# A change to a kernel

A Trainium2 kernel in Tile for eight cores. Each change is traced through the code before it is run; then its result is given, and at the end why.

## The inputs

From the reference program:

~~~python
D_MODEL = 1024
BATCH = 1
SEQ = 256
DEPTH = 1
CHUNK = 64
Q_BLOCK = 128
RWKV_WIDTH = D_MODEL // 2
RWKV_HEAD = 64
RWKV_HEADS = RWKV_WIDTH // RWKV_HEAD
DECAY_LORA = 64
AAA_LORA = 64
GATE_LORA = 128
DIFF_WIDTH = D_MODEL - RWKV_WIDTH
DIFF_HEAD = 64
DIFF_HEADS = DIFF_WIDTH // (2 * DIFF_HEAD)
MEM_LEN = 256
XATTN_HEADS = 4
XATTN_HEAD = D_MODEL // XATTN_HEADS
N_EXPERTS = 32
TOP_K = 4
D_FF = D_MODEL
SWIGLU_LIMIT = 7.0
SWIGLU_ALPHA = 1.702
MOE_BLOCK = 256
NORM_EPS = 1e-5
GN_EPS = 64e-5
RWKV_COL_SIZES = (RWKV_WIDTH, RWKV_WIDTH, RWKV_WIDTH, DECAY_LORA, AAA_LORA, GATE_LORA)
SHIFT_COLS = sum(RWKV_COL_SIZES)
IN_COLS = SHIFT_COLS + 3 * DIFF_WIDTH
kernel_name = "hybrid_rwkv7_diffattn_moe_block"
~~~

The reference program's inputs, by name, type and shape, before any split over the cores:

~~~text
x: bfloat16 [1, 256, 1024]
mem: bfloat16 [1, 256, 1024]
norm1_g: bfloat16 [1, 1024]
w_in: bfloat16 [1, 1024, 3328]
mu_shift: bfloat16 [1, 1792]
w0: bfloat16 [1, 512]
w2: bfloat16 [1, 64, 512]
a0: bfloat16 [1, 512]
a2: bfloat16 [1, 64, 512]
g2: bfloat16 [1, 128, 512]
k_k: bfloat16 [1, 512]
k_a: bfloat16 [1, 512]
r_k: bfloat16 [1, 8, 64]
lnx_g: bfloat16 [1, 512]
lnx_b: bfloat16 [1, 512]
lam_q1: bfloat16 [1, 64]
lam_k1: bfloat16 [1, 64]
lam_q2: bfloat16 [1, 64]
lam_k2: bfloat16 [1, 64]
subln_g: bfloat16 [1, 128]
w_out: bfloat16 [1, 1024, 1024]
norm2_g: bfloat16 [1, 1024]
mem_norm_g: bfloat16 [1, 1024]
wq_x: bfloat16 [1, 1024, 1024]
wkv_x: bfloat16 [1, 1024, 2048]
wo_x: bfloat16 [1, 1024, 1024]
norm3_g: bfloat16 [1, 1024]
router_w: bfloat16 [1, 1024, 32]
router_b: bfloat16 [1, 32]
moe_w1: bfloat16 [1, 32, 1024, 2048]
moe_b1: bfloat16 [1, 32, 2048]
moe_w2: bfloat16 [1, 32, 1024, 1024]
moe_b2: bfloat16 [1, 32, 1024]
final_g: bfloat16 [1024]
~~~

## The kernel

This version passes the check below. Parts that the changes do not touch are left out, as marked.

~~~python
import math
import ml_dtypes
import numpy as np
import concourse.bass as bass
from concourse import mybir
F32 = mybir.dt.float32
BF = mybir.dt.bfloat16
F16 = mybir.dt.float16
FR = mybir.dt.float32r
ACT = mybir.ActivationFunctionType
ALU = mybir.AluOpType
AX = mybir.AxisListType
G8 = [list(range(8))]
# ... lines 14 to 35 left out
def const_table():
    cols, off = [], {}
# ... lines 38 to 41 left out
        off[name] = (sum(c.shape[1] for c in cols), a.shape[1])
# ... lines 43 to 45 left out
    same = lambda n: (r // n) == (c // n)
# ... lines 47 to 71 left out
    add("jrep", (np.arange(4)[:, None] == (c // 32)).astype(np.float32))
    add("iota", np.tile(np.where(np.arange(64) < CAP, np.arange(64) + 1, -1000)[None, :], (128, 1)))
    add("own", (r // 16) == np.arange(8)[None, :])
    e4 = np.zeros((4, 4, 64))
    for e in range(4):
        e4[e, e] = 1
    add("e4", e4.reshape(4, 256))
    return np.concatenate(cols, 1), off
def kernel(tc, ins, outs):
    nc = tc.nc
    out = outs[0]
    V, S, P, T = nc.vector, nc.scalar, nc.gpsimd, nc.tensor
# ... lines 84 to 93 left out
    with (
        tc.tile_pool(name="keep", bufs=1) as kp,
        tc.tile_pool(name="w", bufs=4) as wp,
        tc.tile_pool(name="psA", bufs=5, space=bass.MemoryType.PSUM) as psA,
        tc.tile_pool(name="psB", bufs=3, space=bass.MemoryType.PSUM) as psB,
    ):
        def pa(shape=(128, 512), dt=F32, name="pa"):
            return psA.tile(list(shape), dt, name=name, tag="pa")
        def pb(shape=(128, 512), dt=F32, name="pb"):
            return psB.tile(list(shape), dt, name=name, tag="pb")
        kp0 = kp
        cstB = kp.tile([128, ctab.shape[1] - nsp], BF, name="cstB")
        def C(name, p0=0, p1=128):
            o, w = coff[name]
            return cstA[p0:p1, o : o + w] if o < nsp else cstB[p0:p1, o - nsp : o - nsp + w]
        pool_p1 = tc.tile_pool(name="p1", bufs=1)
        p1 = pool_p1.__enter__()
        cstA = p1.tile([128, nsp], BF, name="cstA")
        lda, ldp = nc.scalar.dma_start, nc.gpsimd.dma_start
        chain = []
        def gate(d, src):
            tc.add_manual_dep(
                d.ins, src.ins.name,
                mybir.DependencyInfo(mybir.DependencyClass.Sync, mybir.DependencyReason.DATA), reason="issue order",
            )
        def ld(depth=4, /, **kw):
            d = nc.sync.dma_start(**kw)
            if len(chain) >= depth:
                gate(d, chain[-depth])
            chain.append(d)
# ... lines 124 to 130 left out
        xt = kp.tile([128, 2, 1024], BF, name="xt")
        x = ins["x"]
        itab = kp.tile([128, 256], F16, name="itab_s")
        i16 = itab[:, 0:128]
        g1b = p1.tile([128, 1024], BF, name="g1b", tag="gain")
# ... lines 136 to 140 left out
        wA = p1.tile([128, 8, 832], BF, name="wA")
        pid2 = pid_sp // 2
        def ldw(dst, n, src, depth=4):
            ld(depth, out=wA[:, :, dst : dst + n], in_=win[:, :, bass.ds(src, n)])
# ... lines 145 to 149 left out
        lora = p1.tile([128, 2, 64], BF, name="lora")
        colb = kp.tile([128, 12], BF, name="colb")
        colc = kp.tile([128, 2], BF, name="colc")
# ... lines 153 to 164 left out
        for i, n in enumerate(("w2", "a2")):
# ... lines 166 to 170 left out
        g2w = p1.tile([128, 64], BF, name="g2w")
        ldp(out=colc[:, 0:1], in_=col(mu[1664:1792]))
        ldp(out=g2w[:], in_=ins["g2"][0])
        lamt = p1.tile([128, 4, 64], BF, name="lamt")
        for i, n in enumerate(["lam_q1", "lam_k1", "lam_q2", "lam_k2"]):
# ... lines 176 to 178 left out
        pool_pm = tc.tile_pool(name="pm", bufs=1, side="right")
        pm = pool_pm.__enter__()
        memt = pm.tile([128, 2, 1024], BF, name="memt")
        ld(out=memt[:], in_=ins["mem"][0].rearrange("(b p) f -> p b f", p=128))
        gmb = pm.tile([128, 1024], BF, name="gmb")
        ld(out=gmb[:], in_=ins["mem_norm_g"][0:1, :].partition_broadcast(128)[:, 0, :])
        wkv = ins["wkv_x"][0].rearrange("(k p) f -> p k f", p=128)
        wk = pm.tile([128, 8, 256], BF, name="wk")
        wv = pm.tile([128, 8, 256], BF, name="wv")
        ld(out=wk[:], in_=wkv[:, :, bass.ds(pid2 * 256, 256)])
        ld(out=wv[:], in_=wkv[:, :, bass.ds(pid2 * 256 + 1024, 256)])
        wout = p1.tile([128, 1024], BF, name="wout")
        ld(out=wout[0:64, :], in_=ins["w_out"][0, bass.ds(pid_sp * 64, 64), :])
        ld(out=wout[64:128, :], in_=ins["w_out"][0, bass.ds(pid_sp * 64 + 512, 64), :])
        wo = pm.tile([128, 2, 512], BF, name="wo")
        ld(out=wo[:], in_=ins["wo_x"][0].rearrange("(k p) f -> p k f", p=128))
        wq = kp.tile([128, 8, 256], BF, name="wq")
        ld(out=wq[:], in_=ins["wq_x"][0].rearrange("(k p) f -> p k f", p=128))
        g4 = pm.tile([4, 3, 256], BF, name="g4")
        for i, v in enumerate([ins["norm2_g"][0], ins["norm3_g"][0], ins["final_g"][:]]):
            lds(out=g4[:, i, :], in_=v.rearrange("(j f) -> j f", j=4))
        rw = kp.tile([128, 8, 32], BF, name="rw")
        lds(out=rw[:], in_=ins["router_w"][0].rearrange("(k p) f -> p k f", p=128))
        rbb = kp.tile([128, 32], BF, name="rbb")
        lds(out=rbb[:], in_=ins["router_b"][0:1, :].partition_broadcast(128)[:, 0, :])
        b1t = kp.tile([4, 2048], BF, name="b1t")
        lds(out=b1t[:], in_=ins["moe_b1"][0])
        b2t = kp.tile([4, 1024], BF, name="b2t")
        lds(out=b2t[:], in_=ins["moe_b2"][0])
        wunits = {}
        w1d, w2d = ins["moe_w1"][0], ins["moe_w2"][0]
        def load_unit(pool, key, tag, after=()):
            e, kind = key
            t = pool.tile([128, 8, 1024], BF, name=f"wu{e}{kind}", tag=tag)
            if kind == "g":
                src = w1d[e, :, 0:1024]
            elif kind == "l":
                src = w1d[e, :, 1024:2048]
            else:
                src = w2d[e]
            src = src.rearrange("(k p) f -> p k f", p=128)
            for q in range(8):
                if kind == "w":
# ... lines 222 to 224 left out
                d = ld(4, out=t[:, ks, cs], in_=src[:, ks, cs])
                if q < len(after) and after[q] is not None:
                    gate(d, after[q])
            wunits[key] = t
        order = []
        for kinds in (("g", "l"), ("w",)):
            for pr in range(2):
                order += [(e, kd_) for kd_ in kinds for e in (2 * pr, 2 * pr + 1)]
        for key in order[:4]:
            load_unit(wp, key, "wu")
        rsn = [0]
        def rsqrt(out, xin, n, eps=None, floor=None):
            rsn[0] += 1
            nm = f"rq{rsn[0]}"
            ta = kp.tile([128, n], F32, name=nm + "a")
            tb = kp.tile([128, n], F32, name=nm + "b")
            tp = kp.tile([128, n], F32, name=nm + "p")
            tx = kp.tile([128, n], F32, name=nm + "x")
            a, b, p, xx = ta[:], tb[:], tp[:], tx[:]
            if eps is not None:
# ... lines 245 to 249 left out
            )
            if n == 1:
                V.scalar_tensor_tensor(b, a, xx, a, op0=ALU.mult, op1=ALU.mult)
                V.tensor_scalar(p, b, 0.375, -1.25, op0=ALU.mult, op1=ALU.add)
                V.tensor_scalar(p, p, b, 1.875, op0=ALU.mult, op1=ALU.add)
                V.tensor_tensor(out, p, a, op=ALU.mult)
            else:
                V.tensor_tensor(b, a, a, op=ALU.mult)
                V.tensor_tensor(b, b, xx, op=ALU.mult)
                V.tensor_scalar(p, b, 0.375, -1.25, op0=ALU.mult, op1=ALU.add)
                V.tensor_tensor(p, p, b, op=ALU.mult)
# ... lines 261 to 267 stand in the diff
            xgs = []
            for b in range(2):
                xg = p1.tile([128, 1024], F16, name=nm + f"xg{b}", tag=f"xg{b}")
                mul.tensor_tensor(xg[:], src[:, b, :], gain[:], op=ALU.mult)
                xgs.append(xg)
            for b in range(2):
                xg = xgs[b]
                sq = p1.tile([128, 1024], BF, name=nm + "sq", tag="nsq")
# ... lines 276 to 282 stand in the diff
                S.copy(dst[:, 4:8, o : o + 128], ptv[:, 4:8, :])
            rsqrt(rs[:], ss[:], 2, eps=1e-5)
            for b in range(2):
                V.tensor_scalar(dg[:, b, :], i16, rs[:, b : b + 1], None, op0=ALU.mult)
            def bcast():
                ps = pb((128, 256), name=nm + "rb")
                T.matmul(ps[:], lhsT=onef[:], rhs=dg[:].rearrange("p a t -> p (a t)"), start=True, stop=True)
                return ps
            return rs, bcast
        xT1 = p1.tile([128, 8, 257], F16, name="xT1")
        V.memset(xT1[:, :, 0:1], 0.0)
        xrs, xrb = stats_T(xt, g1b, xT1, 1, "x", V, p1)
        def proj2m(c0s, name):
            ps = pa((128, len(c0s), 129), name=name)
            for i, c0 in enumerate(c0s):
                for k in range(8):
                    for h in range(2):
                        T.matmul(
                            ps[64 * h : 64 * h + 64, i, :], lhsT=wA[:, k, c0 : c0 + 64],
                            rhs=xT1[:, k, 128 * h : 128 * h + 129],
                            start=(k == 0), stop=(k == 7), tile_position=(0, 64 * h), skip_group_check=True,
# ... lines 304 to 312 left out
        def shift(t, i, m, name):
            a = p1.tile([128, 128], F32, name=name + "a", tag="sha", bufs=2)
            o = p1.tile([128, 128], F16, name=name)
            S.activation(a[:], t[:, i, 1:129], ACT.Copy, scale=omu[:, m : m + 1])
# ... lines 317 to 322 left out
        pdup = pb((128, 12), name="pdup")
# ... lines 324 to 331 left out
        S.copy(rsH[64:128, :], xrb[64:128, 127:256])
# ... lines 333 to 341 left out
        P.tensor_copy(blk[:], C("blk"))
        k_ = shift(proj2e(pk, "pk"), 0, 1, "k")
        S.copy(rsF[:, 1:257], xrb[:])
        sqk = p1.tile([128, 128], FR, name="sqk")
        S.activation(sqk[:], k_[:], ACT.Square, scale=cf[:, 7:8])
# ... lines 347 to 350 left out
        S.activation(thw[:], wd_[:], ACT.Tanh)
        plw = pa((128, 2, 128), name="plw")
        for i, src in enumerate((thw, ad_)):
            for h in range(2):
                hs = slice(64 * h, 64 * h + 64)
                plw_i = T.matmul(
                    plw[hs, i, :], lhsT=lora[hs, i, :], rhs=src[hs, :], start=True, stop=True,
                    tile_position=(64 * h, 64 * h), skip_group_check=True,
                )
        pss = pa((128, 2), name="pss")
# ... lines 361 to 364 left out
        for h in range(2):
            V.tensor_scalar(dgk[:, h, :], i16, inv[:, h : h + 1], None, op0=ALU.mult)
        pinv = pa((128, 128), name="pinv")
        for h in range(2):
            T.matmul(
                pinv[64 * h : 64 * h + 64, :], lhsT=onef[:, 0:64], rhs=dgk[:, h, :], start=True, stop=True,
                tile_position=(0, 64 * h), skip_group_check=True,
# ... lines 372 to 376 left out
        S.activation(sg[:, 0, :], plw[:, 0, :], ACT.Tanh, bias=half[:, 0:1], scale=0.5)
        S.activation(sg[:, 1, :], plw[:, 1, :], ACT.Tanh, bias=half[:, 1:2], scale=0.5)
# ... lines 379 to 381 left out
        V.tensor_tensor_scan(sc[:, 0, :], C("reset"), sig, 0.0, op0=ALU.mult, op1=ALU.add)
# ... lines 383 to 385 left out
        S.activation(en[:], sc[:, 0, :], ACT.Exp, scale=KAP)
        S.activation(ep[:], sc[:], ACT.Exp, scale=-KAP)
# ... lines 388 to 402 left out
        P.tensor_copy(F4[:, 0, :], KR[:, 0, :])
        e64 = ep[:, 0, :].rearrange("p (h t) -> p h t", h=2)[:, :, 63:64].to_broadcast([128, 2, 64])
        hv = lambda ap: ap.rearrange("p (h t) -> p h t", h=2)
        P.tensor_tensor(hv(F4[:, 2, :]), hv(Kh[:]), e64, op=ALU.mult)
        P.tensor_tensor(hv(F4[:, 1, :]), hv(Bh[:]), e64, op=ALU.mult)
        gm = p1.tile([128, 2, 4, 128], F16, name="gm")
        N_ = p1.tile([128, 2, 2, 128], F16, name="N1", tag="NN", bufs=2)
# ... lines 410 to 412 left out
        gmask = C("gmask").rearrange("p (o f) -> p o f", o=1)
        for j in range(2):
            js = slice(64 * j, 64 * j + 64)
            Al = pa((128, 128), name="Al")
            T.matmul(Al[:], lhsT=KR[js, 0, :], rhs=Bh[js, :], start=True, stop=True)
            V.tensor_tensor(N_[:, 1, j, :], Al[:], C("n16l"), op=ALU.mult)
            pg = pa((128, 512), name="pg")
# ... lines 420 to 422 left out
            V.tensor_tensor(N_[:, 0, j, :], pg[:, 0:128], C("n16u"), op=ALU.mult)
            Als.append(Al)
            pgs_.append(pg)
            gram_inst = mmi
        man.__exit__(None, None, None)
        Tc = p1.tile([128, 2, 2, 128], F16, name="T1", tag="TT", bufs=2)
        fl3 = lambda t: t[:].rearrange("p a b t -> p (a b) t")
        V.tensor_tensor(fl3(Tc), fl3(N_), bc3(i16, 4), op=ALU.add)
        for j in range(2):
            Al, pg = Als[j], pgs_[j]
            V.tensor_tensor(B1[:, j, :], Al[:], C("b1l"), op=ALU.mult)
            V.tensor_tensor(B2[:, j, :], Al[:], C("b2l"), op=ALU.mult)
# ... lines 435 to 440 left out
        ptk = pa((128, 4, 128), F16, name="ptk")
        for q, src in enumerate((F4[:, 0, :], F4[:, 1, :], F4[:, 2, :], v_[:])):
            T.transpose(ptk[:, q, :], src, i16)
        tk = p1.tile([128, 4, 2, 64], F16, name="tk")
        S.copy(tk[:].rearrange("p q j t -> p q (j t)"), ptk[:])
        tz = p1.tile([128, 2, 2, 64], F16, name="tz")
        V.memset(tz[:], 0.0)
        P.tensor_copy(tz[64:128, 0, :, :], tk[64:128, 1:3, 0, :])
        P.tensor_copy(tz[0:64, 1, :, :], tk[0:64, 1:3, 1, :])
        RH = p1.tile([128, 2, 2, 64], F16, name="RH")
        V.tensor_copy(RH[:, :, 0, :], ptk[:, 0, :].rearrange("p (j t) -> p j t", j=2))
        pav = pa((128, 2, 64), name="pav")
        for j in range(2):
            T.matmul(pav[:, j, :], lhsT=gm[:, j, 2, :], rhs=tk[:, 3, j, :], start=True, stop=True)
        S.copy(RH[:, :, 1, :], pav[:])
        def l2(t, a):
            return t[:, a].rearrange("p b t -> p (b t)")
        for lev in range(3):
            pu, pl = pa((128, 2, 128), name="pnu"), pa((128, 2, 128), name="pnl")
# ... lines 460 to 463 left out
            Nn = p1.tile([128, 2, 2, 128], F16, name=f"N{2 << lev}", tag="NN", bufs=2)
            V.tensor_copy(Nn[:, 0], pu[:])
            S.copy(Nn[:, 1], pl[:])
            N_ = Nn
            pu, pl = pa((128, 2, 128), name="ptu"), pa((128, 2, 128), name="ptl")
            T.matmul(pl[:].rearrange("p b t -> p (b t)"), lhsT=i16, rhs=l2(Tc, 1), start=True, stop=False, skip_group_check=True)
            for j in range(2):
                T.matmul(pl[:, j, :], lhsT=N_[:, 0, j, :], rhs=Tc[:, 1, j, :], start=False, stop=True, skip_group_check=True)
            for j in range(2):
                T.matmul(pu[:, j, :], lhsT=N_[:, 1, j, :], rhs=Tc[:, 0, j, :], start=True, stop=True)
            Tn = p1.tile([128, 2, 2, 128], F16, name=f"T{2 << lev}", tag="TT", bufs=2)
# ... lines 475 to 505 left out
        for j in range(2):
            T.matmul(
                pq[64 * j : 64 * j + 64, :], lhsT=nWG[:, j, 0, :], rhs=gm[:, j, 1, :], start=True, stop=True,
                tile_position=(0, 64 * j), skip_group_check=True,
# ... lines 510 to 512 left out
        for c in (1, 2):
            j = c // 2
            T.matmul(
                pct[64 * j : 64 * j + 64, :], lhsT=nWG[:, j, 0, :], rhs=tz[:, c - 1, 0, :], start=True, stop=True,
                tile_position=(0, 64 * j), skip_group_check=True,
# ... lines 518 to 520 left out
        for c in range(3):
            j, jn = c // 2, (c + 1) // 2
            o = slice(64 * jn, 64 * jn + 64)
            ph = pa((128, 64), name="ph")
# ... lines 525 to 528 left out
            kw = dict(tile_position=(0, 64 * jn), skip_group_check=True)
            T.matmul(ph[o, :], lhsT=tk_, rhs=tk[rs_, 3, j, :], start=True, stop=False, **kw)
            T.matmul(ph[o, :], lhsT=tb_, rhs=nWG[rs_, j, 1, :], start=False, stop=(c == 0), **kw)
            if c > 0:
# ... lines 533 to 537 left out
                T.matmul(
                    ph[o, :], lhsT=ctt[js, :], rhs=H[c], start=False, stop=True,
                    tile_position=(64 * j, 64 * jn), skip_group_check=True,
# ... lines 541 to 548 left out
        pbon = pa((128, 2), name="pbon")
# ... lines 550 to 553 left out
        for j in range(2):
            P.tensor_scalar(bvt[:, j, :], tk[:, 3, j, :], bon[:, j : j + 1], None, op0=ALU.mult)
        pgd = pb((128, 257), name="pgd")
        for k in range(8):
            pgi = T.matmul(pgd[:], lhsT=wA[:, k, 320:448], rhs=xT1[:, k, :], start=(k == 0), stop=(k == 7))
            if k == 0:
                gate(pgi, plw_i)
# ... lines 561 to 564 left out
        def proj(c0, m, name):
            ps = pb((128, 256), name=name)
# ... lines 567 to 569 left out
        ps = proj(448, 128, "pdq")
        for c in range(2):
            S.copy(qz[64 * c : 64 * c + 64, c, :], ps[64 * c : 64 * c + 64, :])
        ps = proj(576, 128, "pdk")
# ... lines 574 to 577 left out
        gate(V.tensor_copy(gdm[:, 0:1], colc[:, 0:1]), plw_i)
        gate(V.tensor_scalar(gdm[:, 1:2], colc[:, 0:1], -1.0, 1.0, op0=ALU.mult, op1=ALU.add), plw_i)
        sln = kp.tile([128, 1], F32, name="sln")
        gate(V.tensor_scalar(sln[64:128, :], colc[64:128, 1:2], 0.8, None, op0=ALU.mult), gram_inst)
        gda = p1.tile([128, 256], F32, name="gda")
        P.tensor_scalar(gda[:], gdt[:, 1:257], gdm[:, 1:2], None, op0=ALU.mult)
        V.scalar_tensor_tensor(gda[:], gdt[:, 0:256], gdm[:, 0:1], gda[:], op0=ALU.mult, op1=ALU.add)
        sgd = p1.tile([128, 256], F16, name="sgd")
        S.activation(sgd[:], gda[:], ACT.Tanh, scale=0.5)
        P.tensor_scalar(sgd[:], sgd[:], 0.5, 0.5, op0=ALU.mult, op1=ALU.add)
        pgg = pb((128, 256), name="pgg")
        T.matmul(pgg[0:64, :], lhsT=g2w[:], rhs=sgd[:], start=True, stop=True)
        gg = p1.tile([64, 256], F32, name="gg")
        S.copy(gg[:], pgg[0:64, :])
# ... lines 592 to 594 left out
        for j in range(2):
            py = pa((128, 64), name=f"py{j}")
            T.matmul(py[:], lhsT=gm[:, j, 3, :], rhs=tk[:, 3, j, :], start=True, stop=False, skip_group_check=True)
            for h in range(2):
# ... lines 599 to 601 left out
                T.matmul(
                    py[64 * h : 64 * h + 64, :], lhsT=QT[64 * j : 64 * j + 64, 64 * h : 64 * h + 64], rhs=H[c],
                    start=False, stop=False, skip_group_check=True, tile_position=(64 * j, 64 * h),
                )
            T.matmul(py[:], lhsT=gm[:, j, 1, :], rhs=nWG[:, j, 1, :], start=False, stop=True, skip_group_check=True)
            pys.append(py)
# ... lines 608 to 612 left out
        pyT = pa((64, 2, 256), F16, name="pyT")
        for j in range(2):
            yn = p1.tile([128, 64], F16, name=f"yn{j}")
            V.tensor_scalar(yn[:], pys[j][:], mv[:, j, 0:1], rsy[:, j : j + 1], op0=ALU.subtract, op1=ALU.mult)
            T.transpose(pyT[:, 1, 128 * j : 128 * j + 128], bvt[:, j, :], i16)
            T.transpose(pyT[:, 0, 128 * j : 128 * j + 128], yn[:], i16)
        o1 = p1.tile([64, 256], F32, name="o1")
        S.activation(o1[:], pyT[:, 0, :], ACT.Identity, scale=cf[0:64, 10:11], bias=cf[0:64, 11:12])
# ... lines 621 to 623 left out
        pvd = pb((128, 2, 128), name="pvd")
# ... lines 625 to 630 left out
        for b in range(2):
            S.activation(vd[:, b, :], pvd[:, b, :], ACT.Copy, scale=xrs[:, b : b + 1])
        lp = p1.tile([128, 2, 64], F32, name="lp")
        lv = lamt[:].rearrange("p (a b) f -> p a b f", b=2)
        gate(V.tensor_tensor(lp[:], lv[:, :, 0, :], lv[:, :, 1, :], op=ALU.mult), gram_inst)
# ... lines 636 to 641 left out
        um = C("umask")
# ... lines 643 to 649 left out
        for i in range(2):
            nk = 128 * (i + 1)
            psc = pb((128, 2, 256), name="psc")
            for c in range(2):
                if i == 1:
                    T.matmul(
                        psc[:, c, 0:128], lhsT=qz[:, c, 128:256], rhs=kd[:, 0:128],
                        start=True, stop=True, skip_group_check=True,
                    )
                T.matmul(
                    psc[:, c, nk - 128 : nk], lhsT=qz[:, c, 128 * i : 128 * i + 128], rhs=kd[:, nk - 128 : nk],
                    start=True, stop=False, skip_group_check=True,
                )
                T.matmul(
                    psc[:, c, nk - 128 : nk], lhsT=um[0:1, 0:128], rhs=um[0:1, 128:256],
                    start=False, stop=True, skip_group_check=True,
                )
            pscs.append(psc)
        for i in range(2):
# ... lines 669 to 675 left out
            for c in range(2):
                S.activation(
                    pe[:, c, 0:nk], psc[:, c, 0:nk], ACT.Exp, bias=mx[:, c : c + 1], scale=dsc[:, 0, i : i + 1],
# ... lines 679 to 687 left out
            pat = pb((128, 256), F16, name="pat")
            for kt in range(i + 1):
                T.transpose(pat[:, 128 * kt : 128 * kt + 128], at[:, 128 * kt : 128 * kt + 128], i16)
            aT = p1.tile([128, 256], F16, name=f"aT{i}")
            S.copy(aT[:, 0:nk], pat[:, 0:nk])
            po = pb((128, 128), name="po")
            for kt in range(i + 1):
                T.matmul(
                    po[:], lhsT=aT[:, 128 * kt : 128 * kt + 128], rhs=vd[:, kt, :], start=(kt == 0), stop=(kt == i)
                )
            od = p1.tile([128, 128], F32, name=f"od{i}")
            V.tensor_copy(od[:], po[:])
            osq = p1.tile([128, 128], F16, name=f"osq{i}")
            S.activation(osq[:], po[:], ACT.Square, scale=128.0**-0.5, accum_out=oss[:, i : i + 1])
            ods.append(od)
        rsqrt(ors[:], oss[:], 2, eps=1e-5)
        pot = pb((128, 256), F16, name="pot")
        for i in range(2):
            on = p1.tile([128, 64], F16, name=f"on{i}")
# ... lines 707 to 721 stand in the diff
        sx = kp.tile([128, 2, 32], BF, name="sx")
        for b in range(2):
            V.tensor_scalar(sx[:, b, :], C(f"sum{b}"), own[:], None, op0=ALU.mult)
        s1 = kp.tile([128, 2, 1024], F16, name="s1")
# ... lines 726 to 736 stand in the diff
        lg = kp.tile([128, 33], F32, name="lg")
        P.memset(lg[:], 0.0)
        lgr = kp.tile([128, 8, 33], F32, name="lgr")
        pool_w2 = tc.tile_pool(name="w2p", bufs=3, reuse_waits="tile")
        wp2 = pool_w2.__enter__()
        pool_p2 = tc.tile_pool(name="p2", bufs=1, reuse_waits="tile")
        kp = pool_p2.__enter__()
        r1 = kp.tile([128, 2, 1024], F16, name="r1")
        def alltoall(dst, src):
            fl = lambda t: (t if isinstance(t, bass.AP) else t[:]).rearrange("p b f -> p (b f)")
            with tc.collective(replica_groups=G8, shared_outs=[fl(dst)], sems=1) as cc:
                (recv,) = cc.sems
                inc = cc.remote_dma_broadcast_einops(
                    fl(dst), fl(src), remote_sem=recv, rearrange="R (S p) f -> S (R p) f"
                )
                cc.wait_inc(recv, inc, acquire=[fl(dst)])
                return cc.last_trigger
        tr1 = alltoall(r1, s1)
        load_unit(wp2, order[4], "wu2")
        p2 = kp
        def row_rs(hsrc, nm):
            sq = p2.tile([128, 256], BF, name=nm + "sq")
            ssf = p2.tile([128, 1], F32, name=nm + "ss")
            S.activation(sq[:], hsrc[:], ACT.Square, accum_out=ssf[:])
            return rs_from(ssf, nm)
        def rs_from(ssf, nm):
            rs = p2.tile([128, 1], F32, name=nm + "rs")
            ps = pa((128, 1), name=nm + "ps")
# ... lines 765 to 767 left out
        bjf = kp0.tile([128, 128], F32, name="bjf")
        P.tensor_copy(bjf[:], C("bj"))
        def sum4(recv, pieces, extra=None):
            ps = pa((128, 256), name="psum4")
            for j in range(4):
                o = ps[32 * j : 32 * j + 32, :]
                mm = [(lh, rh) for lh, rh in pieces(j)]
                for n, (lh, rh) in enumerate(mm):
                    T.matmul(o, lhsT=lh, rhs=rh, start=(n == 0), stop=(n == len(mm) - 1), tile_position=(0, 32 * j))
            return ps
        ph1 = sum4(
            r1,
            lambda j: [(sx[:, b, :], xt[:, b, 256 * j : 256 * j + 256]) for b in range(2)]
            + [(C(f"sum{b}"), r1[:, b, 256 * j : 256 * j + 256]) for b in range(2)],
        )
        h1n = kp.tile([128, 256], F16, name="h1n")
        V.tensor_tensor(h1n[:], ph1[:], gj[:, 0, :], op=ALU.mult)
        h1 = kp.tile([128, 256], F32, name="h1")
        S.copy(h1[:], ph1[:])
        def rowT(src, nm):
            ps = pa((128, 2, 128), F16, name=nm + "p")
            for k in range(2):
                T.transpose(ps[:, k, :], src[:, 128 * k : 128 * k + 128], i16)
            t = kp.tile([128, 2, 128], F16, name=nm)
            V.tensor_copy(t[:], ps[:])
            return t
# ... lines 794 to 805 stand in the diff
        vmT = pm.tile([128, 2, 256], F16, name="vmT")
        def mem_kv():
            for wt, dst in ((wk, kmT), (wv, vmT)):
                for d in range(2):
                    ps = pb((128, 256), name="pkv")
                    for k in range(8):
                        T.matmul(
                            ps[:], lhsT=wt[:, k, 128 * d : 128 * d + 128], rhs=memT[:, k, :], start=(k == 0), stop=(k == 7)
                        )
                    if dst is kmT:
                        V.tensor_tensor(dst[:, d, :], ps[:], rsM[:], op=ALU.mult)
                    else:
                        S.copy(dst[:, d, :], ps[:])
        mem_kv()
        vp = kp0.tile([128, 2, 512], F16, name="vp")
        for kt in range(2):
            ps = pb((128, 512), name="pvp")
            for d in range(2):
                T.matmul(
                    ps[:], lhsT=vmT[:, d, 128 * kt : 128 * kt + 128], rhs=wo[:, d, :], start=(d == 0), stop=(d == 1)
                )
            S.activation(vp[:, kt, :], ps[:], ACT.Copy, scale=mrs[:, kt : kt + 1])
# ... lines 828 to 841 stand in the diff
        qT = kp.tile([128, 2, 256], F16, name="qT")
        for d in range(2):
            ps = pa((128, 256), name="pqx")
            for k in range(8):
                j, blk = k // 2, k % 2
                rv = HT[:, :, blk, j, :].rearrange("p r (b q) -> p b r q", b=2)
                T.matmul(
                    ps[:].rearrange("p (b r q) -> p b r q", b=2, r=8), lhsT=wq[:, k, 128 * d : 128 * d + 128], rhs=rv,
                    start=(k == 0), stop=(k == 7),
                )
            (S.copy if d else V.tensor_copy)(qT[:, d, :], ps[:])
        pxs = pa((128, 2, 256), name="pxs")
# ... lines 854 to 863 left out
        for b in range(2):
            S.activation(
                xe[:, b, :], pxs[:, b, :], ACT.Exp, bias=xm[:, b : b + 1], scale=rsq_[:, 0, b : b + 1], accum_out=xsum[:, b : b + 1]
            )
        V.reciprocal(xsum[:], xsum[:])
        pxt = pb((128, 2, 2, 128), F16, name="pxt")
        for b in range(2):
            for kt in range(2):
                T.transpose(pxt[:, b, kt, :], xe[:, b, 128 * kt : 128 * kt + 128], i16)
# ... lines 873 to 876 left out
        for b in range(2):
            ps = pa((128, 512), name="pxo")
            for kt in range(2):
                T.matmul(ps[:], lhsT=xT[:, b, kt, :], rhs=vp[:, kt, :], start=(kt == 0), stop=(kt == 1))
            if b:
                S.activation(s2[:, b, :], ps[:], ACT.Copy, scale=xsum[:, b : b + 1])
            else:
                V.tensor_scalar(s2[:, b, :], ps[:], xsum[:, b : b + 1], None, op0=ALU.mult)
        tr3 = alltoall(r2, s2)
        load_unit(wp2, order[6], "wu2")
        load_unit(wp3, order[7], "wu3")
        load_unit(wp3, order[8], "wu3")
        ph2 = sum4(
            r2, lambda j: [(C(f"hs{j // 2}{b}"), r2[:, b, 256 * (j % 2) : 256 * (j % 2) + 256]) for b in range(2)]
        )
        V.tensor_tensor(h2[:], ph2[:], h1[:], op=ALU.add)
        h2g = kp.tile([128, 256], F16, name="h2g")
# ... lines 894 to 907 stand in the diff
            j, bk = k // 2, k % 2
# ... lines 909 to 915 stand in the diff
            p2 = kp = mp
            for key in order[9:]:
                load_unit(wp, key, "wu")
            m8 = mp.tile([128, 2, 8], F32, name="m8")
            for b in range(2):
                V.max(m8[:, b, :], lgr[:, b, 0:32])
            lo = lgr[:, 0:2, bass.ds(pid_v * 4, 4)]
            mk = mp.tile([128, 2, 4], BF, name="mk")
            V.tensor_tensor(mk[:], lo, m8[:, :, 3:4].to_broadcast([128, 2, 4]), op=ALU.is_ge)
            ppos = pb((128, 2, 4), name="ppos")
            T.matmul(ppos[:, 0, :], lhsT=C("triu"), rhs=mk[:, 0, :], start=True, stop=True, skip_group_check=True)
            T.matmul(ppos[:, 1, :], lhsT=C("triu"), rhs=mk[:, 1, :], start=True, stop=False, skip_group_check=True)
            T.matmul(ppos[:, 1, :], lhsT=C("ones"), rhs=mk[:, 0, :], start=False, stop=True, skip_group_check=True)
            cnt = mp.tile([128, 1], mybir.dt.int32, name="cnt")
            posm = mp.tile([128, 8], F32, name="posm")
            V.tensor_tensor(
# ... lines 932 to 937 stand in the diff
                for b in range(2):
                    for e in range(4):
                        q = 4 * b + e
                        eng.tensor_scalar(
                            dst[:, q, :], iota, pos[:, q : q + 1], w(b, e), op0=ALU.is_equal, op1=ALU.mult
                        )
            w_rs = lambda b, e: lgr[:, b, 32:33]
            make_sel(sel, posm, w_rs, V)
            xg = mp.tile([128, 8, 256], F16, name="xg")
            sel2 = sel[:].rearrange("p (b e) f -> p b (e f)", b=2)
            def gather():
                for q in range(4):
                    ps = pa((128, 2, 256), name="pxg")
                    for bk in range(2):
                        for b in range(2):
                            T.matmul(
                                ps[:, bk, :], lhsT=r3[:, 2 * q + b, 128 * bk : 128 * bk + 128], rhs=sel2[:, b, :],
                                start=(b == 0), stop=(b == 1),
                            )
                    (S.copy if q % 2 else V.tensor_copy)(xg[:, 2 * q : 2 * q + 2, :], ps[:])
            gather()
            eo = mp.tile([128, 2, 8], F32, name="eo")
            nm8 = mp.tile([128, 2], F32, name="nm8")
            V.tensor_scalar(nm8[:], m8[:, :, 0], -1.0, None, op0=ALU.mult)
            gs = mp.tile([128, 2], F32, name="gs")
            lof = mp.tile([128, 2, 4], F32, name="lof")
# ... lines 964 to 968 left out
            gl = mp.tile([128, 2, 4], F32, name="gl")
# ... lines 970 to 973 left out
            gsel = mp.tile([128, 8, 64], F16, name="gsel")
            glh = mp.tile([128, 2, 4], F32, name="glh")
            V.tensor_scalar(glh[:], gl[:], 0.5, None, op0=ALU.mult)
            w_gl = lambda b, e: glh[:, b, e : e + 1]
            make_sel(gsel, posm, w_gl, P)
            gsT = mp.tile([128, 2, 2, 128], F16, name="gsT")
            def slots_T(dst):
                pgs = pb((128, 2, 2, 128), F16, name="pgs")
                gsf = gsel[:].rearrange("p (b r e) f -> p b r (e f)", b=2, r=2)
                for pr in range(2):
                    for b in range(2):
                        T.transpose(pgs[:, pr, b, :], gsf[:, b, pr, :], i16)
                S.copy(dst[:], pgs[:])
            slots_T(gsT)
            glb = mp.tile([128, 2, 4], F16, name="glb")
            V.tensor_copy(glb[:], gl[:])
            pgl = pb((4, 2, 128), F16, name="pgl")
            for b in range(2):
                T.transpose(pgl[:, b, :], glb[:, b, :], i16)
# ... lines 993 to 999 stand in the diff
                P.memset(t, 0.0)
            rA = [h16(wq[:, 4 * hf : 4 * hf + 4, :].rearrange("p a f -> p (a f)")) for hf in range(2)]
            h3 = kmT[:].rearrange("p a f -> p (a f)").bitcast(F32)
# ... lines 1003 to 1049 stand in the diff
                for k in range(8):
                    for ei, e in enumerate(es):
                        T.matmul(
                            ps[64 * ei : 64 * ei + 64, :], lhsT=aT[:, k, 64 * ei : 64 * ei + 64],
                            rhs=wt(e)[:, k, cs],
                            start=(k == 0), stop=(k == 7), skip_group_check=True, tile_position=(0, 64 * ei),
                        )
# ... lines 1057 to 1063 stand in the diff
                aT2 = mp.tile([128, 8, 128], F16, name="aT2")
# ... lines 1065 to 1070 stand in the diff
                    make_sel(gsel, posm, w_gl, P)
                    gather()
# ... lines 1073 to 1079 stand in the diff
                            layer2(es, aT2, ys[pr], hf, lambda e: wbuf[e % 2])
                    for hf in range(2):
                        for b in range(2):
                            ps = pa((128, 512), name="pcx")
                            for q in range(2):
                                T.matmul(
                                    ps[:], lhsT=gsT2[:, q, b, :], rhs=ys[q][:, 512 * hf : 512 * hf + 512],
# ... lines 1087 to 1092 stand in the diff
                y = ys[pr]
                for hf in range(2):
                    cs = slice(512 * hf, 512 * hf + 512)
                    layer2(es, aT, y, hf, lambda e: wunits[(e, "w")])
                    if pr == 0:
                        continue
                    for b in range(2):
                        ps = pa((128, 512), name="pcb")
                        T.matmul(ps[:], lhsT=glT[:, b, :], rhs=b2t[:, cs], start=True, stop=False)
                        if b:
                            T.matmul(ps[:], lhsT=i16, rhs=sA[hf][:, b, :], start=False, stop=False)
                        for q in range(2):
                            T.matmul(ps[:], lhsT=gsT[:, q, b, :], rhs=ys[q][:, cs], start=False, stop=(q == 1))
                        if b:
                            S.copy(sA[hf][:, b, :], ps[:])
                        else:
                            V.tensor_tensor(sA[hf][:, b, :], ps[:], sA[hf][:, b, :], op=ALU.add)
                    alltoall(rA[hf], sA[hf])
                    js = slice(64 * hf, 64 * hf + 64)
                    for j in (2 * hf, 2 * hf + 1):
                        for b in range(2):
                            T.matmul(
                                ph3[32 * j : 32 * j + 32, :], lhsT=C(f"sum{b}"),
                                rhs=rA[hf][:, b, 256 * (j % 2) : 256 * (j % 2) + 256],
                                start=(b == 0), stop=(b == 1), tile_position=(0, 32 * j), skip_group_check=True,
# ... lines 1118 to 1121 left out
            fin = mp.tile([128, 256], BF, name="fin")
            V.scalar_tensor_tensor(fin[:], h3, rs4[:], gj[:, 2, :], op0=ALU.mult, op1=ALU.mult)
            r4 = s1[:].rearrange("p b (c f) -> p (b c) f", c=4).bitcast(BF)
            with tc.collective(replica_groups=G8, shared_outs=[r4], sems=1) as cc:
                (recv,) = cc.sems
                inc = cc.remote_dma_broadcast_einops(
                    r4, fin[:], remote_sem=recv, repeat="R (i p) f -> S (R p) i f", sizes={"p": 16}
                )
                cc.wait_inc(recv, inc, acquire=[r4])
# ... lines 1131 to 1138 left out
~~~

## The check

Each version is built for the chip and then run in the instruction-level simulator with its race detector on. The run must end, and the outputs must be finite and agree with the reference within bounds. A version can fail by a data race, a semaphore race, a deadlock, NaN or inf, wrong values, a read of memory that it has not written, or a refusal by the build. The simulator fills memory that was never written with NaN and refuses most reads of bytes that still belong to an earlier tile. Tile gives a tile its slot at its first write; tiles of one tag take their slots in the order in which the code first writes them, while other ready work may be reordered; a deadlock over slots is found when the kernel is built. The race detector takes semaphore waits and drains, with what follows from them, as order. Queue order serves between TensorE's matmuls and transposes, except in the row-tile case below; on another engine it does not order a compute instruction's write after an earlier compute instruction's read, whatever the distance. It also counts as data races, when nothing orders them, two engines on one PSUM bank and 32-partition quadrant, reads included; two matmuls from different row tiles of one tiling mode into one bank and quadrant; and two Pool instructions in which different Q7 cores both read or both write the same 16 partitions, the cores being counted from each operand's start partition. A wait on an engine's compute instruction covers its earlier compute instructions. Most reads of SBUF or PSUM bytes last written under another tensor's name are refused, padding included.

## Change 1, to the kernel above

~~~diff
--- before.py
+++ after.py
@@ -261,7 +261,7 @@
                 V.scalar_tensor_tensor(out, p, 1.875, a, op0=ALU.add, op1=ALU.mult)
         def bc3(ap, n):
             return ap.rearrange("p (o f) -> p o f", o=1).to_broadcast([128, n, 128])
-        def stats_T(src, gain, dst, off, nm, mul, p1):
+        def stats_T(src, gain, dst, off, nm, mul, p1, after=None):
             ss = p1.tile([128, 2], F32, name=nm + "ss")
             rs = p1.tile([128, 2], F32, name=nm + "rs")
             dg = p1.tile([128, 2, 128], F32, name=nm + "dg", tag="dg")
@@ -276,7 +276,9 @@
                 S.activation(sq[:], src[:, b, :], ACT.Square, scale=1.0 / 32, accum_out=ss[:, b : b + 1])
                 pt = pb((128, 1024), F16, name=nm + "pt")
                 for k in range(8):
-                    T.transpose(pt[:, 128 * k : 128 * k + 128], xg[:, 128 * k : 128 * k + 128], i16)
+                    ti = T.transpose(pt[:, 128 * k : 128 * k + 128], xg[:, 128 * k : 128 * k + 128], i16)
+                    if after is not None and k == 0:
+                        gate(ti, after)
                 ptv = pt[:].rearrange("p (k t) -> p k t", k=8)
                 o = off + 128 * b
                 V.tensor_copy(dst[:, 0:4, o : o + 128], ptv[:, 0:4, :])
@@ -707,15 +709,6 @@
             V.tensor_scalar(on[:], ods[i][:, bass.ds(pidh_v * 64, 64)], ors[:, i : i + 1], None, op0=ALU.mult)
             T.transpose(pot[64:128, 128 * i : 128 * i + 128], on[:], i16)
         V.tensor_scalar(yT[64:128, :], pot[64:128, :], sln[64:128, :], None, op0=ALU.mult)
-        memT = pm.tile([128, 8, 256], F16, name="memT")
-        mrs, mrb = stats_T(memt, gmb, memT, 0, "m", P, pm)
-        rsM = pm.tile([128, 256], F32, name="rsM")
-        S.copy(rsM[:], mrb()[:])
-        gj = kp0.tile([128, 3, 256], BF, name="gj")
-        for i in range(3):
-            ps = pb((128, 256), name="pgj")
-            T.matmul(ps[:], lhsT=C("jrep", 0, 4), rhs=g4[:, i, :], start=True, stop=True)
-            S.copy(gj[:, i, :], ps[:])
         own = kp.tile([128, 1], F32, name="own")
         oo = coff["own"][0]
         gate(V.tensor_copy(own[:], cstB[:, bass.ds(pid_v + oo - nsp, 1)]), kd_inst)
@@ -726,11 +719,21 @@
         for b in range(2):
             for hf in range(2):
                 ps = pa((128, 512), name="pout")
-                T.matmul(
+                oi = T.matmul(
                     ps[:], lhsT=yT[:, 128 * b : 128 * b + 128], rhs=wout[:, 512 * hf : 512 * hf + 512],
                     start=True, stop=True,
                 )
                 (S.copy if hf else V.tensor_copy)(s1[:, b, 512 * hf : 512 * hf + 512], ps[:])
+                out_i = oi
+        gj = kp0.tile([128, 3, 256], BF, name="gj")
+        for i in range(3):
+            ps = pb((128, 256), name="pgj")
+            gate(T.matmul(ps[:], lhsT=C("jrep", 0, 4), rhs=g4[:, i, :], start=True, stop=True), out_i)
+            S.copy(gj[:, i, :], ps[:])
+        memT = pm.tile([128, 8, 256], F16, name="memT")
+        mrs, mrb = stats_T(memt, gmb, memT, 0, "m", P, pm, out_i)
+        rsM = pm.tile([128, 256], F32, name="rsM")
+        S.copy(rsM[:], mrb()[:])
         pool_p1.__exit__(None, None, None)
         h2 = kp.tile([128, 256], F32, name="h2")
         r3 = kp.tile([128, 8, 256], F16, name="r3")
@@ -794,12 +797,17 @@
         hT = rowT(h1n, "hT")
         HT = kp.tile([128, 8, 2, 4, 32], F16, name="HT")
         htf = HT[:].rearrange("p r k j t -> p r (k j t)")
-        with tc.collective(replica_groups=G8, shared_outs=[htf], sems=1) as cc:
-            (recv,) = cc.sems
-            inc = cc.remote_dma_broadcast_einops(
-                htf, hT[:].rearrange("p k t -> p (k t)"), remote_sem=recv, repeat="R p f -> S p R f"
-            )
-            cc.wait_inc(recv, inc, acquire=[htf])
+        rs2 = row_rs(h1, "n2")
+        rsx = kp.tile([128, 8, 1], F32, name="rsx")
+        with tc.collective(replica_groups=G8, shared_outs=[htf, rsx[:]], sems=2) as cc:
+            ih = cc.remote_dma_broadcast_einops(
+                htf, hT[:].rearrange("p k t -> p (k t)"), remote_sem=cc.sems[0], repeat="R p f -> S p R f"
+            )
+            ir = cc.remote_dma_broadcast_einops(
+                rsx[:], rs2[:], remote_sem=cc.sems[1], repeat="R (i p) f -> S (R p) i f", sizes={"p": 16}
+            )
+            cc.wait_inc(cc.sems[0], ih, acquire=[htf])
+            cc.wait_inc(cc.sems[1], ir, acquire=[rsx[:]])
             tr2 = cc.last_trigger
         load_unit(wp2, order[5], "wu2")
         kmT = kp0.tile([128, 2, 256], F16, name="kmT")
@@ -828,14 +836,6 @@
         pool_pm.__exit__(None, None, None)
         pool_w3 = tc.tile_pool(name="w3", bufs=2, side="right", reuse_waits="tile")
         wp3 = pool_w3.__enter__()
-        rs2 = row_rs(h1, "n2")
-        rsx = kp.tile([128, 8, 1], F32, name="rsx")
-        with tc.collective(replica_groups=G8, shared_outs=[rsx[:]], sems=1) as cc:
-            (recv,) = cc.sems
-            inc = cc.remote_dma_broadcast_einops(
-                rsx[:], rs2[:], remote_sem=recv, repeat="R (i p) f -> S (R p) i f", sizes={"p": 16}
-            )
-            cc.wait_inc(recv, inc, acquire=[rsx[:]])
         rsq_ = kp.tile([128, 2, 2], F32, name="rsq_")
         V.tensor_scalar(rsq_[:, 0, :], rsx[:, 0:2, 0], 0.0625, None, op0=ALU.mult)
         V.tensor_scalar(rsq_[:, 1, :], rsx[:, 0:2, 0], -0.0625, None, op0=ALU.mult)
@@ -894,14 +894,7 @@
         V.tensor_tensor(h2g[:], h2[:], gj[:, 1, :], op=ALU.mult)
         xT3 = rowT(h2g, "xT3")
         rs3 = row_rs(h2, "n3")
-        def bcast_rows(dst, src):
-            with tc.collective(replica_groups=G8, shared_outs=[dst[:]], sems=1) as cc:
-                (recv,) = cc.sems
-                inc = cc.remote_dma_broadcast_einops(
-                    dst[:], src[:], remote_sem=recv, repeat="R (i p) f -> S (R p) i f", sizes={"p": 16}
-                )
-                cc.wait_inc(recv, inc, acquire=[dst[:]])
-        bcast_rows(r3, h2g)
+        rows = "R (i p) f -> S (R p) i f"
         plg = pb((128, 32), name="plg")
         R = slice(0, 32)
         for k in range(8):
@@ -909,7 +902,11 @@
             T.matmul(plg[R, :], lhsT=xT3[:, bk, 32 * j : 32 * j + 32], rhs=rw[:, k, :], start=(k == 0), stop=(k == 7))
         V.scalar_tensor_tensor(lg[R, 0:32], plg[R, :], rs3[R], rbb[R], op0=ALU.mult, op1=ALU.add)
         V.tensor_copy(lg[R, 32:33], rs3[R])
-        bcast_rows(lgr, lg)
+        with tc.collective(replica_groups=G8, shared_outs=[r3[:], lgr[:]], sems=2) as cc:
+            i3 = cc.remote_dma_broadcast_einops(r3[:], h2g[:], remote_sem=cc.sems[0], repeat=rows, sizes={"p": 16})
+            il = cc.remote_dma_broadcast_einops(lgr[:], lg[:], remote_sem=cc.sems[1], repeat=rows, sizes={"p": 16})
+            cc.wait_inc(cc.sems[0], i3, acquire=[r3[:]])
+            cc.wait_inc(cc.sems[1], il, acquire=[lgr[:]])
         pool_p2.__exit__(None, None, None)
         kp = kp0
         with tc.tile_pool(name="m", bufs=1, reuse_waits="tile") as mp:
@@ -932,6 +929,7 @@
                 posm[:].rearrange("p (b e) -> p b e", b=2), ppos[:], mk[:], op=ALU.mult
             )
             V.tensor_reduce(cnt[96:128, :], ppos[96:128, 1, :], axis=AX.X, op=ALU.max)
+            big = nc.values_load(cnt[127:128, 0:1], min_val=0, max_val=256)
             iota = C("iota")
             sel = mp.tile([128, 8, 64], F16, name="sel")
             def make_sel(dst, pos, w, eng):
@@ -993,7 +991,6 @@
             glT = mp.tile([4, 2, 128], F16, name="glT")
             S.copy(glT[:], pgl[:])
             e4 = C("e4", 0, 4).rearrange("p (e f) -> p e f", e=4)
-            aTs = []
             h16 = lambda ap: ap.bitcast(F16).rearrange("p (b f) -> p b f", b=2)
             sA = [h16(xt[:, hf, :]) for hf in range(2)]
             for t in sA:
@@ -1003,47 +1000,57 @@
             sq4 = onef[:].bitcast(BF)
             ss4 = mp.tile([128, 1], F32, name="ss4")
             ph3 = psB.tile([128, 256], F32, name="ph3", tag="pb")
-            def layer1(es, wt, aT=None, load=None):
-                hp = {}
-                for kind in ("g", "l"):
-                    co = 0 if kind == "g" else 1024
-                    if load is not None:
-                        load(kind)
-                    tl = [pa((128, 512), name="phh") for _ in range(2)]
+            def up(es, kind, wt, load=None):
+                co = 0 if kind == "g" else 1024
+                if load is not None:
+                    load(kind)
+                tl = [pa((128, 512), name="phh") for _ in range(2)]
+                for hf in range(2):
+                    for ei, e in enumerate(es):
+                        T.matmul(
+                            tl[hf][64 * ei : 64 * ei + 64, :], lhsT=e4[:, e, :],
+                            rhs=b1t[:, co + 512 * hf : co + 512 * hf + 512],
+                            start=True, stop=False, skip_group_check=True, tile_position=(0, 64 * ei),
+                        )
+                for k in range(8):
                     for hf in range(2):
                         for ei, e in enumerate(es):
                             T.matmul(
-                                tl[hf][64 * ei : 64 * ei + 64, :], lhsT=e4[:, e, :],
-                                rhs=b1t[:, co + 512 * hf : co + 512 * hf + 512],
-                                start=True, stop=False, skip_group_check=True, tile_position=(0, 64 * ei),
+                                tl[hf][64 * ei : 64 * ei + 64, :], lhsT=xg[:, k, 64 * e : 64 * e + 64],
+                                rhs=wt(e, kind)[:, k, 512 * hf : 512 * hf + 512],
+                                start=False, stop=(k == 7), skip_group_check=True, tile_position=(0, 64 * ei),
                             )
-                    for k in range(8):
-                        for hf in range(2):
-                            for ei, e in enumerate(es):
-                                T.matmul(
-                                    tl[hf][64 * ei : 64 * ei + 64, :], lhsT=xg[:, k, 64 * e : 64 * e + 64],
-                                    rhs=wt(e, kind)[:, k, 512 * hf : 512 * hf + 512],
-                                    start=False, stop=(k == 7), skip_group_check=True, tile_position=(0, 64 * ei),
-                                )
-                    hp[kind] = tl
-                aT = mp.tile([128, 8, 128], F16, name="aT", tag="aT", bufs=2) if aT is None else aT
+                return tl
+            def swish(tl, ths=None):
+                r = []
                 for hf in range(2):
                     gmn = mp.tile([128, 512], F32, name="gmn", tag="gmn", bufs=2)
-                    V.tensor_scalar(gmn[:], hp["g"][hf][:], 7.0, None, op0=ALU.min)
-                    th = mp.tile([128, 512], F32, name="th", tag="th", bufs=2)
-                    S.activation(th[:], gmn[:], ACT.Tanh, scale=0.851)
-                    V.scalar_tensor_tensor(th[:], th[:], 1.0, gmn[:], op0=ALU.add, op1=ALU.mult)
+                    V.tensor_scalar(gmn[:], tl[hf][:], 7.0, None, op0=ALU.min)
+                    th = mp.tile([128, 512], F32, name="th", tag="th", bufs=2)[:] if ths is None else ths[hf]
+                    S.activation(th, gmn[:], ACT.Tanh, scale=0.851)
+                    V.scalar_tensor_tensor(th, th, 1.0, gmn[:], op0=ALU.add, op1=ALU.mult)
+                    r.append(th)
+                return r
+            def gated(th, tl, acs=None):
+                r = []
+                for hf in range(2):
                     ln = mp.tile([128, 512], F32, name="ln", tag="ln", bufs=1)
-                    V.tensor_scalar(ln[:], hp["l"][hf][:], 7.0, -7.0, op0=ALU.min, op1=ALU.max)
-                    ac = mp.tile([128, 512], F16, name="ac", tag="ac", bufs=2)
-                    V.scalar_tensor_tensor(ac[:], ln[:], 1.0, th[:], op0=ALU.add, op1=ALU.mult)
+                    V.tensor_scalar(ln[:], tl[hf][:], 7.0, -7.0, op0=ALU.min, op1=ALU.max)
+                    ac = mp.tile([128, 512], F16, name="ac", tag="ac", bufs=2)[:] if acs is None else acs[hf]
+                    V.scalar_tensor_tensor(ac, ln[:], 1.0, th[hf], op0=ALU.add, op1=ALU.mult)
+                    r.append(ac)
+                return r
+            def act_T(acs, aT):
+                for hf in range(2):
                     pt = pb((128, 4, 128), F16, name="pact")
                     for k in range(4):
-                        T.transpose(pt[:, k, :], ac[:, 128 * k : 128 * k + 128], i16)
+                        T.transpose(pt[:, k, :], acs[hf][:, 128 * k : 128 * k + 128], i16)
                     S.copy(aT[:, 4 * hf : 4 * hf + 4, :], pt[:])
-                return aT
-            for pr in range(2):
-                aTs.append(layer1((2 * pr, 2 * pr + 1), lambda e, kind: wunits[(e, kind)]))
+            aTs = [mp.tile([128, 8, 128], F16, name=f"aT_{i}") for i in range(2)]
+            wu = lambda e, kind: wunits[(e, kind)]
+            act_T(gated(swish(up((0, 1), "g", wu)), up((0, 1), "l", wu)), aTs[0])
+            th1 = swish(up((2, 3), "g", wu))
+            ac1 = gated(th1, up((2, 3), "l", wu))
             def layer2(es, aT, y, hf, wt):
                 cs = slice(512 * hf, 512 * hf + 512)
                 ps = pa((128, 512), name="pyy")
@@ -1057,7 +1064,6 @@
                 S.copy(y[:, 512 * hf : 512 * hf + 256], ps[:, 0:256])
                 V.tensor_copy(y[:, 512 * hf + 256 : 512 * hf + 512], ps[:, 256:512])
             ys = [vp[:].rearrange("p a f -> p (a f)"), mp.tile([128, 1024], F16, name="y1")[:]]
-            big = nc.values_load(cnt[127:128, 0:1], min_val=0, max_val=256)
             with tc.If(big > CAP):
                 wbuf = [wp2.tile([128, 8, 1024], BF, name=f"wx{i}", tag="wu2") for i in range(2)]
                 gsT2 = mp.tile([128, 2, 2, 128], F16, name="gsT2")
@@ -1065,6 +1071,8 @@
                 def wx(e, kind):
                     src = {"g": w1d[e, :, 0:1024], "l": w1d[e, :, 1024:2048], "w": w2d[e]}[kind]
                     nc.sync.dma_start(out=wbuf[e % 2][:], in_=src.rearrange("(k p) f -> p k f", p=128))
+                scr = wp2.tile([128, 8, 1024], BF, name="wx2", tag="wu2")
+                acb = [scr[:, i, 0:512].bitcast(F16) for i in range(2)]
                 with tc.For_i(0, 256 // CAP - 1, iteration_sync="reg_based"):
                     V.tensor_scalar(posm[:], posm[:], -float(CAP), None, op0=ALU.add)
                     make_sel(sel, posm, w_rs, V)
@@ -1073,7 +1081,10 @@
                     slots_T(gsT2)
                     for pr in range(2):
                         es = (2 * pr, 2 * pr + 1)
-                        layer1(es, lambda e, kind: wbuf[e % 2], aT2, lambda kind: [wx(e, kind) for e in es])
+                        wb = lambda e, kind: wbuf[e % 2]
+                        lw = lambda kind: [wx(e, kind) for e in es]
+                        thx = swish(up(es, "g", wb, lw))
+                        act_T(gated(thx, up(es, "l", wb, lw), acb), aT2)
                         for e in es:
                             wx(e, "w")
                         for hf in range(2):
@@ -1087,6 +1098,7 @@
                                     start=(q == 0), stop=(q == 1),
                                 )
                             V.tensor_tensor(sA[hf][:, b, :], ps[:], sA[hf][:, b, :], op=ALU.add)
+            act_T(ac1, aTs[1])
             for pr in range(2):
                 es = (2 * pr, 2 * pr + 1)
                 aT = aTs[pr]
~~~

### Trace

1. Hunks in order.
 - `stats_T` gains `after`; transpose k==0 of each `pt` (tag pb) can be gated.
 - The `memT`/`rsM`/`gj` block leaves its place after `yT`, and returns after the `pout` loop, gated on `out_i`.
 - `row_rs(h1)` and `rsx` move up. HT and rsx share one collective with `sems=2`.
 - `bcast_rows` goes. r3 and lgr share one collective with `sems=2`.
 - `values_load(cnt)` moves ahead of `make_sel`.
 - `layer1` becomes `up`, `swish`, `gated` and `act_T`. The `aTs` become two named tiles.
 - The If takes a third `wu2` tile `scr`, with `acb` views in it.
 - `act_T(ac1, aTs[1])` comes after the If.

2. Do the moved blocks have every input still alive? `g4`, `memt`, `gmb` and `memT` are in `pm`, which closes much later. `C("jrep", 0, 4)` is in `cstA` or `cstB`. Even `cstA`, in p1, is alive, because `pool_p1.__exit__` stands after the new block. The first reader of `gj` is `V.tensor_tensor(h1n[:], ph1[:], gj[:, 0, :]...)`, and that of `rsM` and `memT` is `mem_kv`, both later in the code. No reader stands between the old and the new place: `own`, `sx` and the printed `s1` lines use none of them.

3. Can the gates form a cycle? `out_i` is the matmul of b=1, hf=1. It needs `yT`, from `pot` (pb), and a pa slot freed by earlier copies. The pb tiles now written after it are pgj ×3, mpt ×2 and the broadcast. Three pb slots rotate as `S.copy` and `V.tensor_copy` read them. Nothing that `out_i` needs takes a pb slot behind these, so the edges point forward only. A TensorE-on-TensorE gate is already used as `gate(pgi, plw_i)`. If k=1 went ahead of the gated k=0, the result would be the same: each transpose has its own 128 F16 columns (256 bytes, aligned), and by the Trainium skill's PSUM page transposes of 2-byte elements overwrite and never accumulate.

4. PSUM size of `pt`: 1024 × 2 = 2048 bytes, one bank, unchanged.

5. HT/rsx collective. `rs2` needs `h1`, written by `S.copy(h1[:], ph1[:])` above, and `bjf`, copied before `sum4`. `rsx` is `kp.tile` with kp being p2 at the old place and the new one alike. Could one wait be met by the other broadcast's increments? HT uses `cc.sems[0]` with count `ih`, rsx uses `cc.sems[1]` with `ir`, and each wait names its own. Both outputs are in `shared_outs`, so a peer's write into either waits for this core's ready signal. The first read of `rsx` is the `rsq_` line, after the acquire. The removed collective's wait on rsx is thus replaced by the second `wait_inc`. `tr2` is still assigned inside the block.

6. Is there a cross-core cycle now that HT's collective also sends rs2? rs2 depends only on r1's exchange and local work, so every core reaches the trigger without HT.

7. r3/lgr collective. Sources: `h2g` [128,256] into r3 [128,8,256], and `lg` [128,33] into lgr [128,8,33]. The pattern `R (i p) f -> S (R p) i f` with p=16 gives i=8 and R·p=128, as the removed helper did. `lg[R, 0:32]` and `lg[R, 32:33]` are written before the block; the other partitions come from `P.memset`. `xT3`, `rs3` and `plg` use only local data, so nothing between the old r3 broadcast and the new one needs r3. Its first reader is `gather`, later. h2g is in p2, which exits after both triggers.

8. `values_load`. cnt[96:128] is written by the `tensor_reduce` on the line above, and the read is of partition 127. Does a wait for it on the SP queue close a loop with `order[9:]`? Those loads wait for the readers of wp slots, that is `up((0,1), ...)` on TensorE. TensorE reads `cnt` itself and needs nothing from SP's load of the register. Units (0,g), (1,g), (0,l), (1,l) were loaded long before. There is no loop. The register then lives until `tc.If`, and no printed line rewrites it.

9. Layer 1, pair 0. `up` takes two pa banks for g, and `swish` reads them. The next `up` takes two for l, and `gated` reads them. Four of five slots are held at the peak. Pair 1's g takes the fifth and one that swish of pair 0 has freed. Python evaluates `swish(up(..,"g"))` before `up(..,"l")`, so the code order suits the slots. Matmuls: the bias starts each 64-partition half with `start=True`, then k=0, a middle k=4 and k=7 accumulate with `start=False`. For ei=0 and ei=1 the outputs are different quadrants, so one start does not clear the other's bits.

10. Tags. th has bufs=2: pair 1's th waits for the reads by pair 0's `gated`, already emitted. ac has bufs=2: pair 0's two are released by `act_T(..., aTs[0])`; pair 1's two stay live through the If. Does the If ask for tag ac and so deadlock? No: there `acs` is `acb`, and the branch `if acs is None` makes no tile. th, gmn and ln inside the loop are free, since `gated(th1, ...)` has been emitted.

11. `scr`. wu2 has three slots, holding (2,g), (3,g), (2,l). wx0, wx1 and wx2 need all three inside the If. Is a unit still needed later? All three are read by `up((2,3),"g")` and `up((2,3),"l")`, both before the If, and the deferred `act_T(ac1, ...)` reads only ac. The `w` units are in wp and wp3: order[8] is (0,w) in wp3, and order[9:] is in wp. So every slot can be released. First writes inside the loop go wx0, wx1 (DMA), then wx2 (gated), matching the creation order.

12. `acb[i]` is `scr[:, i, 0:512]` bitcast from BF to F16, 2 bytes to 2 bytes, [128,512]. VectorE writes all 512 columns and act_T reads 4 × 128 = 512 of them, under the same tensor name. Pair 1's write in a trip follows pair 0's transposes by tile tracking. Trips number 256/64 − 1 = 3 if CAP is 64, matching the width of sel.

13. `xg` is overwritten by `gather()` in the If. Pair 1's `up` was emitted before it, so its values are already in ac1. `aTs[1]` is first written after the If and read by `layer2` for pr=1 after that. `aTs[0]` is untouched by the loop, which uses `aT2`.

14. Space: the aT tag with two buffers becomes two tiles of 2 KiB, the same sum, provided that a tile without a tag is keyed by its name. `od{i}`, both kept live in a bufs=1 pool, shows that it is. `scr` sits in an existing slot.

15. Operands: `V.scalar_tensor_tensor(ac, ln[:], 1.0, th[hf])` has both inputs in SBUF from partition 0, with an F16 output to SBUF. The transposes pair F16 input with F16 PSUM output. Legal.

16. Weighing: no fault was found. The riskiest new access is `scr` taking the third wu2 slot inside the If; it closes at `ac1 = gated(th1, up((2, 3), "l", wu))`, the last reader of those units, emitted ahead of the If. What remains open is how the builder treats two broadcasts in one collective and a register held across more code. The forecast is that the version passes.

Verdict before the run: it passes the check (chance of passing: 86 in 100).

### Result

The version passed the check.

## Why change 1 passed

A near version deadlocked:

~~~text
concourse.bass_interp.DeadlockException: Deadlock detected!
Tile pxg_1566 (needed by I-1531, BassTileConditionalBlock from kernel.py::1062) is waiting for a slot of tag 'pa' of pool 'psA' (bufs=5); only 2 of that tag's slots are held (by phh_1492, phh_1493), but this control-flow block can't start until as many are free as its body uses.
If the tiles on a line above must be live at the same time, raise bufs= for their tag or give some of them another tag.
Core 0, ins I-1909, InstTensorScalarPtr from kernel.py::1037 deadlocked waiting for instruction I-1843, InstTensorScalarPtr from kernel.py::1037 to start in instruction I-1909
[cut]
~~~

From that version to this one:

~~~diff
--- before.py
+++ after.py
@@ -1032,19 +1032,24 @@
                     r.append(th)
                 return r
-            def gated(th, tl, aT):
+            def gated(th, tl, acs=None):
+                r = []
                 for hf in range(2):
                     ln = mp.tile([128, 512], F32, name="ln", tag="ln", bufs=1)
                     V.tensor_scalar(ln[:], tl[hf][:], 7.0, -7.0, op0=ALU.min, op1=ALU.max)
-                    ac = mp.tile([128, 512], F16, name="ac", tag="ac", bufs=2)
-                    V.scalar_tensor_tensor(ac[:], ln[:], 1.0, th[hf], op0=ALU.add, op1=ALU.mult)
+                    ac = mp.tile([128, 512], F16, name="ac", tag="ac", bufs=2)[:] if acs is None else acs[hf]
+                    V.scalar_tensor_tensor(ac, ln[:], 1.0, th[hf], op0=ALU.add, op1=ALU.mult)
+                    r.append(ac)
+                return r
+            def act_T(acs, aT):
+                for hf in range(2):
                     pt = pb((128, 4, 128), F16, name="pact")
                     for k in range(4):
-                        T.transpose(pt[:, k, :], ac[:, 128 * k : 128 * k + 128], i16)
+                        T.transpose(pt[:, k, :], acs[hf][:, 128 * k : 128 * k + 128], i16)
                     S.copy(aT[:, 4 * hf : 4 * hf + 4, :], pt[:])
             aTs = [mp.tile([128, 8, 128], F16, name=f"aT_{i}") for i in range(2)]
             wu = lambda e, kind: wunits[(e, kind)]
-            gated(swish(up((0, 1), "g", wu)), up((0, 1), "l", wu), aTs[0])
+            act_T(gated(swish(up((0, 1), "g", wu)), up((0, 1), "l", wu)), aTs[0])
             th1 = swish(up((2, 3), "g", wu))
-            tl1 = up((2, 3), "l", wu)
+            ac1 = gated(th1, up((2, 3), "l", wu))
             def layer2(es, aT, y, hf, wt):
                 cs = slice(512 * hf, 512 * hf + 512)
@@ -1068,5 +1073,5 @@
                     nc.sync.dma_start(out=wbuf[e % 2][:], in_=src.rearrange("(k p) f -> p k f", p=128))
                 scr = wp2.tile([128, 8, 1024], BF, name="wx2", tag="wu2")
-                thb = [scr[:, 4 * i : 4 * i + 1, :].rearrange("p a f -> p (a f)").bitcast(F32) for i in range(2)]
+                acb = [scr[:, i, 0:512].bitcast(F16) for i in range(2)]
                 with tc.For_i(0, 256 // CAP - 1, iteration_sync="reg_based"):
                     V.tensor_scalar(posm[:], posm[:], -float(CAP), None, op0=ALU.add)
@@ -1079,6 +1084,6 @@
                         wb = lambda e, kind: wbuf[e % 2]
                         lw = lambda kind: [wx(e, kind) for e in es]
-                        thx = swish(up(es, "g", wb, lw), thb)
-                        gated(thx, up(es, "l", wb, lw), aT2)
+                        thx = swish(up(es, "g", wb, lw))
+                        act_T(gated(thx, up(es, "l", wb, lw), acb), aT2)
                         for e in es:
                             wx(e, "w")
@@ -1094,5 +1099,5 @@
                                 )
                             V.tensor_tensor(sA[hf][:, b, :], ps[:], sA[hf][:, b, :], op=ALU.add)
-            gated(th1, tl1, aTs[1])
+            act_T(ac1, aTs[1])
             for pr in range(2):
                 es = (2 * pr, 2 * pr + 1)
~~~

The weakest place is the block `with tc.If(big > CAP)`, whose body takes psA banks through `pxg`, `phh`, `pyy` and `pcx`. The message gives the rule: the control-flow block cannot start until as many slots of the tag are free as its body uses. Tag `pa` has five slots.

The near version ran `tl1 = up((2, 3), "l", wu)` before the If and read it only after, in `gated(th1, tl1, aTs[1])`. The message names the two banks held, `phh_1492` and `phh_1493`. Three slots stayed free and the block could not start, while the read that would free the other two stood behind it.

This version runs `ac1 = gated(th1, up((2, 3), "l", wu))` first. Both l banks are then read before the If, and `swish` has already read the g banks. Of pair 1's layer 1, only the two F16 `ac` tiles in SBUF cross the block, and `act_T(ac1, aTs[1])` takes its `pb` banks afterwards.

The scratch changed to match. `th1` no longer crosses, so the loop may use tag `th`. The `ac` tag's two slots are held instead, so the loop writes `acb`, views of `scr`, and asks for no `ac` slot. `scr` finds a free `wu2` slot because pair 1's `up` calls, the last readers of units held there, stand before the If.

On a chip. No chip run of this version is shown, and a pass in the simulator leaves that open.

The trace in hindsight. The forecast was right. Steps 10, 11 and 13 carried it: `ac` is not requested inside the loop, the three `wu2` slots can be released, and pair 1's values are "already in ac1". What the trace never counted is `pa` at the entry of the If, the very limit on which the near version stopped. Step 9 counted that tag only for layer 1 and noted that `gated` reads the l banks, which supplies the fact without drawing the conclusion. Step 16 therefore named the `wu2` slot as the riskiest place rather than the psA banks. The pass settles its two open doubts for the simulator: two broadcasts in one collective, and the register held from `values_load` to the If. Step 12's 64 for `CAP` rested on a left-out line, inferred from the width of `sel`.

To carry over. When work is split around a Tile If, count for each pool tag the tiles written before it and read after it that its body does not use, where that read cannot be reordered ahead of the If; the slots left must cover the slots of that tag that the body uses, since the block starts only then.
